# A change to a kernel

A Trainium2 kernel in raw Bass. Each change is traced through the code before it is run; then its result is given, and at the end why.

## The inputs

From the reference program:

~~~python
D_MODEL = 1024
BATCH = 1
SEQ = 1024
DEPTH = 2
DEC_BATCH = 8
DEC_SEQ = 1
PAST_LEN = 512
PAGE_SIZE = 128
N_A = DEPTH // 2
N_B = DEPTH - N_A
N_HEADS = 16
HEAD_DIM = D_MODEL // N_HEADS
CONV_W = 3
D_FF = -(-8 * D_MODEL // (3 * 256)) * 256
Q_BLOCK = 128
ALPHA = (2 * DEPTH) ** 0.25
BETA = (8 * DEPTH) ** -0.25
LN_EPS = 1e-5
ATTN_SCALE = HEAD_DIM ** -0.5
FORGET_BIAS = 3.0
kernel_name = "yoco_shortconv_fox_decoder_step"
_drawn_inputs = setup_inputs
def setup_inputs(seed: int = 0) -> dict:
    key = jax.random.key(seed)
    ks = jax.random.split(key, 20)
    n_pages = PAST_LEN // PAGE_SIZE
    n_used = DEC_BATCH * n_pages
    n_pool = (5 * n_used + 3) // 4
    def nrm(k, shape, s):
        return jax.random.normal(k, shape, jnp.float32) * s
    page_table = jax.random.permutation(ks[0], n_pool)[:n_used].reshape(DEC_BATCH, n_pages).astype(jnp.int32)
    d_inv = D_MODEL ** -0.5
    return {
        "x_prompt": nrm(ks[1], (BATCH, SEQ, D_MODEL), 1.0),
        "x_sample": nrm(ks[2], (DEC_BATCH, DEC_SEQ, D_MODEL), 1.0),
        "cache_k": nrm(ks[3], (n_pool, PAGE_SIZE, N_HEADS, HEAD_DIM), 1.0),
        "cache_v": nrm(ks[4], (n_pool, PAGE_SIZE, N_HEADS, HEAD_DIM), 1.0),
        "cache_logf": jax.nn.log_sigmoid(FORGET_BIAS + nrm(ks[5], (n_pool, PAGE_SIZE, N_HEADS), 1.0)),
        "state_conv": nrm(ks[6], (N_A, DEC_BATCH, CONV_W - 1, D_MODEL), 1.0),
        "page_table": page_table,
        "a_w_in": nrm(ks[7], (N_A, D_MODEL, 3 * D_MODEL), d_inv),
        "a_conv_w": nrm(ks[8], (N_A, CONV_W, D_MODEL), CONV_W ** -0.5),
        "a_w_out": nrm(ks[9], (N_A, D_MODEL, D_MODEL), BETA * d_inv),
        "b_w_q": nrm(ks[10], (N_B, D_MODEL, D_MODEL), d_inv),
        "b_w_o": nrm(ks[11], (N_B, D_MODEL, D_MODEL), BETA * d_inv),
        "kv_w": nrm(ks[12], (D_MODEL, 2 * D_MODEL), d_inv),
        "f_w": nrm(ks[13], (D_MODEL, N_HEADS), d_inv),
        "f_b": FORGET_BIAS + nrm(ks[14], (N_HEADS,), 0.1),
        "ffn_w_gu": nrm(ks[15], (DEPTH, D_MODEL, 2 * D_FF), d_inv),
        "ffn_w_down": nrm(ks[16], (DEPTH, D_FF, D_MODEL), BETA * D_FF ** -0.5),
        "ln_g": 1.0 + nrm(ks[17], (DEPTH, 2, D_MODEL), 0.02),
        "ln_b": nrm(ks[18], (DEPTH, 2, D_MODEL), 0.02),
    }
def setup_inputs(seed=0):
    import zlib
    import numpy as np
    out = dict(_drawn_inputs(seed))
    spreads = {}
    factors = {'cache_logf': 3.489}
    for name, (base, spread) in spreads.items():
        noise = np.random.default_rng([zlib.crc32(name.encode()), seed]).standard_normal(out[name].shape)
        drawn = base * np.exp(spread * noise) if base else spread * noise
        out[name] = __import__('jax').numpy.asarray(drawn.astype(out[name].dtype))
    for name, factor in factors.items():
        out[name] = (out[name] * factor).astype(out[name].dtype)
    return out
~~~

## The kernel

This version passes the check below. Parts that the changes do not touch are left out, as marked.

~~~python
from contextlib import ExitStack
import numpy as np
import concourse.bass as bass
from concourse import mybir
from concourse.alu_op_type import AluOpType as ALU
F32 = mybir.dt.float32
F32R = mybir.dt.float32r
BF16 = mybir.dt.bfloat16
I32 = mybir.dt.int32
ACT = mybir.ActivationFunctionType
AX = mybir.AxisListType.X
P = 128
# ... lines 13 to 17 left out
NCH = 3
# ... lines 19 to 28 left out
DEPTH = 2
# ... lines 30 to 66 left out
LN_COUNTS = {"r": 0, "mean": NCH, "cent": NCH * KB, "q": NCH * KB, "s2": 2 * NCH, "dsum": 3 * NCH, "rsb": 0,
# ... lines 68 to 77 left out
WQ = KH * P
NP = 2 * LAST
MULTS = 7
BANK_A, BANK_C, BANK_E = (3, 4), (5, 6), (0, 1)
M_N1K1, M_N1K2, M_S2, M_S1, M_S3, M_N2K2, M_S4 = range(MULTS)
# ... lines 83 to 85 left out
PAIR_COUNTS = {"wsum": 4 * NP, "whigh": MULTS * NP, "wlow": MULTS * NP, "made": 2 * MULTS * NP, "saved": 6 * NP,
               "formed": (GATED + FORMED) * LAST, "gate": 4 * LAST, "tsum": 4, "phigh": 4 + FG, "plow": 4 + FG, "whole": NCH}
# ... lines 88 to 94 left out
    def at(self, k, n):
        return self.sems[k], n + self.start[k]
# ... lines 97 to 114 left out
def build(nc, a):
    ctx = ExitStack()
    with ctx:
# ... lines 118 to 210 left out
        pair_w = []
        for q, (area, last) in enumerate(((sua, lo_ring[1]), (sxa, sxa))):
            at = area.at
            raw = area.put(f"pair_raw{q}", [P, 6 * WQ], F32)
# ... lines 215 to 219 left out
            place = {M_N1K1: 0, M_N1K2: 1, M_S3: 2, M_N2K2: 3, M_S1: 4, M_S2: 5}
            pair_w.append({"load": [raw[:, m * WCOLS:(m + 1) * WCOLS] for m in range(2)],
                           "raw": [raw[:, place[k] * WQ:(place[k] + 1) * WQ] if k in place else s4[0][:, :] for k in range(MULTS)],
# ... lines 223 to 256 left out
        ka.at = Z_END
# ... lines 258 to 334 left out
        full = [sem(f"full{c}") for c in range(NCH)]
# ... lines 336 to 348 left out
        ln = [Norm(ln_sems, i) for i in range(2 * DEPTH)]
# ... lines 350 to 370 left out
        at = {k: sem(f"at_{k}") for k in
              ("khi", "klo", "sfull", "sdr", "exp", "rinv", "rfull", "rcopy", "tfull", "pthi", "ptlo", "ofull", "ohalf", "osum", "odone")}
# ... lines 373 to 387 left out
        def _(sp):
            def load(n, off, src, freed, dst=None):
                s = off % WR
                if freed is not None:
                    done, count = freed
                    count = count if isinstance(count, int) else sp.to_reg(count)
# ... lines 394 to 399 left out
            def used(unit):
                return full[NCH - 1], unit - WR + 1
# ... lines 402 to 424 left out
            def load_ffn(l):
# ... lines 426 to 431 left out
                def after(done, count):
                    count = count if isinstance(count, int) else sp.to_reg(count)
                    apart(sp)
                    sp.wait_ge(done, count)
                def pair(i, q):
                    for m in range(2):
                        sp.dma_start(pair_w[q]["load"][m].rearrange("p (k n) -> p k n", k=KB),
# ... lines 439 to 449 left out
                for q in range(3):
                    gate_up(n0 + q, q // 2, q % 2, (full[q], g0))
                gate_up(n0 + 3, 1, 1, (full[0], g0 + 3))
                sp.wait_ge(*ln[2 * l].at("lo", NCH * KB // 2))
                sp.wait_ge(*ln[2 * l].at("lod", NCH * KB // 2))
                pair(0, 0)
                sp.wait_ge(*p.at("tsum", 4))
# ... lines 457 to 471 left out
                sp.wait_ge(*p.at("made", 2 * MULTS * (NP - 1) + 2 * (M_S2 + 1)))
# ... lines 473 to 498 left out
            def load_page(b, g, j):
                page = sp.value_load(pt[0:1, bass.ds(b * PPB + g, 1)], min_val=0, max_val=a["cache_k"].shape[0] - 1)
                used = sp.to_reg(PPB * b + g + 1) if not isinstance(b, int) else PPB * b + g + 1
# ... lines 502 to 508 left out
            def load_kvq(it, m, keys):
                freed, dst = used(g0 + 3 * it + m), None
                if isinstance(it, int) and it == 0:
                    if m < 2:
                        sp.wait_ge(w_hi, n0 + m - WR + 1)
                    freed = (None, prs[0].at("made", 2 * MULTS * NP), (full[0], g0 + 2))[m]
                    dst = (eraw[2][:, :], wraw[:, 0, :], None)[m]
                if isinstance(it, int) and it == 1 and m == 0:
                    freed = (full[NCH - 1], g0 + 2)
# ... lines 518 to 535 left out
            sp.wait_ge(*ln[1].at("lo", NCH * KB // 2))
            sp.wait_ge(*ln[1].at("lod", NCH * KB // 2))
# ... lines 538 to 581 left out
            sp.wait_ge(full[NCH - 1], UNITS["o"])
# ... lines 583 to 656 left out
        def _(pool):
# ... lines 658 to 679 left out
            def low_of(n, raw, hi, lo):
                pool.wait_ge(w_hi, n + 1)
                pool.tensor_tensor(lo, raw, f32(hi), ALU.subtract).then_inc(w_lo, 1)
# ... lines 683 to 685 left out
                low_of(n, eraw[j][:, :], ehi[j][:, :], elo[j][:, :])
            for j in range(3):
                low(j, j)
            with pool.Fori(1, KB) as m:
                for j in range(3):
                    low(3 * m + j, j)
            def ln_sum(i, m, final, c=None):
                s, p = ln[i], ln[i].pieces
                pool.wait_ge(*final)
                s1, xm = part(ln_s1[:, :], c), part(x32[:, m, :], c)
                if m == 1:
                    pool.tensor_tensor(s1, part(x32[:, 0, :], c), xm, ALU.add).then_inc(s["s1"], 1)
                else:
                    pool.wait_ge(*s.at("s1", p.total(m - 1, c)))
                    pool.tensor_tensor(s1, s1, xm, ALU.add).then_inc(s["s1"], 1)
            def ln_squares_sum(i, c):
                s = ln[i]
                cols = slice(c * CH, (c + 1) * CH)
                pool.wait_ge(*s.at("q", c * KB + 4))
                pool.tensor_tensor(ln_qa[:, 0:2, cols], ln_qa[:, 0:2, cols], ln_qa[:, 2:4, cols], ALU.add).then_inc(s["s2"], 1)
                pool.wait_ge(*s.at("s2", 2 * c + 1))
                pool.tensor_tensor(sl(ln_qa[:, 0, :], c), sl(ln_qa[:, 0, :], c), sl(ln_qa[:, 1, :], c), ALU.add).then_inc(s["s2"], 1)
            def ln_low(i, c, a, b):
                s = ln[i]
                for m in range(a + a % 2, b, 2):
                    j = c * KB + m
                    pool.wait_ge(*s.at("hi", j + 1))
                    pool.tensor_tensor(sl(xl[:, m, :], c), ln_t[:, j % 6, :] if i == 1 else sl(x32[:, m, :], c),
                                       f32(sl(xh[:, m, :], c)), ALU.subtract).then_inc(s["lo"], 1)
            def odd_whole(l, c):
                pool.wait_ge(*ln[2 * l].at("lod", (c + 1) * KB // 2))
                cols = slice(c * CH, (c + 1) * CH)
                pool.tensor_tensor(x32[:, 1:KB:2, cols], f32(xh[:, 1:KB:2, cols]), f32(xl[:, 1:KB:2, cols]),
                                   ALU.add).then_inc(prs[l]["whole"], 1)
            def proj_low(stage, i):
                n, g0 = SLOTS[stage], UNITS[stage]
                def whole(m):
                    return ln[i].at("r", NCH * (m + 1)) if i == 0 else (free[NCH - 1], g0 + m + 1)
                def chunk(m, c):
                    u = m - CUT
                    return ln[i].at("r", NCH * CUT + (KB - CUT) * c + u + 1) if i == 0 else (free[u], g0 + CUT + c + 1)
                for m in range(CUT - 1):
                    low(n + m + WR, n + m + WR)
                    ln_sum(i, m + 1, whole(m + 1))
                ln_sum(i, CUT, chunk(CUT, 0), 0)
                low(n + CUT - 1 + WR, n + CUT - 1 + WR)
                for m in range(CUT + 1, KB):
                    ln_sum(i, m, chunk(m, 0), 0)
                ln_squares_sum(i, 0)
                for m in range(CUT, KB):
                    ln_sum(i, m, chunk(m, 1), 1)
                ln_sum(i, CUT, chunk(CUT, 2), 2)
                ln_low(i, 0, 0, 2)
                low(n + KB, n + KB)
                ln_sum(i, CUT + 1, chunk(CUT + 1, 2), 2)
                ln_low(i, 0, 2, 6)
                low(n + KB + 1, n + KB + 1)
                for m in range(CUT + 2, KB):
# ... lines 744 to 752 stand in the diff
            def down_low(i, nxt=None):
                st = ffn[i // 2]
                def chunk(m, c):
                    return st.at("sum", DBANKS + (LAST - 1) * KB * NCH + c * KB + m + 1)
                for m in range(1, KB):
                    ln_sum(i, m, chunk(m, 0), 0)
                for m in range(1, KB):
                    ln_sum(i, m, chunk(m, 1), 1)
                    if m == 2:
                        ln_squares_sum(i, 0)
                    if nxt is not None and m == 5:
                        extra_low(nxt, 2)
                    if nxt is not None and m == 6:
                        low(nxt + 1, 0)
                for m in range(1, KB):
                    ln_sum(i, m, chunk(m, 2), 2)
                    if i == 1 and m in (2, 3, 4):
                        ln_low(i, 0, 2 * (m - 2), 2 * (m - 1))
                    if m == 4:
                        ln_squares_sum(i, 1)
                if i == 1:
                    ln_low(i, 0, 6, 8)
                    ln_low(i, 1, 0, 4)
                ln_squares_sum(i, 2)
            def ffn_low(l):
                n0 = SLOTS[f"ffn{l}"]
                p = prs[l]
                def pair(u, q):
                    for k in range(MULTS):
                        pool.wait_ge(*p.at("whigh", MULTS * u + k + 1))
                        if k == 0:
                            pool.wait_ge(*p.at("wsum", 4 * u + 4))
                        pool.tensor_tensor(pair_w[q]["lo"][k], pair_w[q]["raw"][k], f32(pair_hi[k][:, :]),
                                           ALU.subtract).then_inc(p["wlow"], 1)
                low(n0 + 3, n0 + 3)
                pair(0, 0)
                pool.wait_ge(*p.at("phigh", 3))
                pool.tensor_tensor(tl[T_3][:, :, :], traw[T_3][:, :, :], f32(th[T_3][:, :, :]), ALU.subtract).then_inc(p["whole"], 1)
                with pool.Fori(0, LAST - 1) as i:
                    pair(2 * i + 1, 1)
                    pair(2 * i + 2, 0)
                pair(NP - 1, 1)
                for grp in range(FG - 1):
                    n = n0 + 4 + 2 * grp
                    for d in range(2):
                        if grp % 2:
                            low_of(n + d, wraw[:, 1 + d, :], whi[:, 1 + d, :], wlo[:, 1 + d, :])
                        else:
                            low_of(n + d, even_raw[d][:, :], even_hi[d][:, :], even_lo[d][:, :])
                n = n0 + 4 + 2 * (FG - 1)
                extra_low(n, 0)
                for half in range(2):
                    cols = slice(half * 512, half * 512 + 512)
                    low_of(n + 1 + half, eraw[1][:, cols], ehi[1][:, cols], elo[1][:, cols])
            for j in range(3):
                low(SLOTS["out"] + j, SLOTS["out"] + j)
            proj_low("out", 0)
            ffn_low(0)
# ... lines 811 to 823 left out
            def store_k(it, j):
                ready = pool.to_reg(2 * it + j + 1) if not isinstance(it, int) else 2 * it + j + 1
# ... lines 826 to 828 left out
            def store_vtok(it):
                ready = pool.to_reg(2 * it + 4) if not isinstance(it, int) else 2 * it + 4
# ... lines 831 to 833 left out
            def store_vst(it):
                ready = pool.to_reg(2 * it + 4) if not isinstance(it, int) else 2 * it + 4
# ... lines 836 to 842 left out
            def store_ktok(it, j):
                x = 2 * it + j - KB
                ready = pool.to_reg(2 * x + 4) if not isinstance(it, int) else 2 * x + 4
# ... lines 846 to 880 left out
            def k_split(b, e):
                loaded = pool.to_reg(16 * 5 * (b + e)) if not isinstance(b, int) else 16 * 5 * (b + e)
# ... lines 883 to 886 left out
                pool.tensor_tensor(kl[e][:, :], kd[e][:, :], f32(kh[e][:, :]), ALU.subtract).then_inc(at["klo"], 1)
            def sample_values(b, g):
# ... lines 889 to 891 left out
                loaded = pool.to_reg(32 * b + 16 * (g // 2 + 1)) if not isinstance(b, int) else 32 * b + 16 * (g // 2 + 1)
                taken = pool.to_reg(b + 1) if not isinstance(b, int) else b + 1
                added = pool.to_reg(PPB * b + g + 2) if not isinstance(b, int) else PPB * b + g + 2
                made = pool.to_reg((PPB - 1) * b + g) if not isinstance(b, int) else (PPB - 1) * b + g
# ... lines 896 to 909 left out
            def first_split():
# ... lines 911 to 914 left out
                pool.tensor_tensor(klf[:, :], kdf[:, :], f32(khf[:, :]), ALU.subtract).then_inc(at["klo"], 1)
# ... lines 916 to 930 left out
            def head_pair(b):
                sample_values(b, 0)
                if not isinstance(b, int):
# ... lines 934 to 943 left out
            def last_sum(st):
                e, j = st // STEPS, st % STEPS
                cols = slice(j * 2 * P, (j + 1) * 2 * P)
                pool.wait_ge(sm["o"], PPB * (KB - 1) + min(st + 2, PPB) + 2)
                if st:
                    pool.wait_ge(at["osum"], st)
                pool.wait_ge(at["ohalf"], st + 1)
                pool.tensor_tensor(ost[e * DH:(e + 1) * DH, cols], oe[e][0:DH, cols], otmp[:, st % 2, :], ALU.add).then_inc(at["osum"], 1)
            sample_values(KB - 1, 0)
            sample_values(KB - 1, 1)
            for st in range(PAIR):
                last_sum(st)
# ... lines 956 to 962 left out
            s = ln[3]
# ... lines 964 to 967 left out
        def _(act):
            def high_of(n, raw, hi, rel):
# ... lines 970 to 972 left out
                act.activation(hi, raw, ACT.Copy).then_inc(w_hi, 1)
            def high(n, off, rel, r=None):
                s = off % WR
                use = (n - s) // WR + 1 if isinstance(n, int) else r
# ... lines 977 to 992 left out
            def conv_block(m):
                for c in range(NCH):
                    act.wait_ge(full[c], 3 * m + 1)
                    act.activation(sl(csb, c), ps[:, c, 0:CH], ACT.Copy).then_inc(free[c], 1)
                high(3 * m + 3, 0, (full[2], 3 * m + 1), r=m + 2)
                high(3 * m + 4, 1, (full[2], 3 * m + 2), r=m + 2)
# ... lines 999 to 1002 left out
                high(3 * m + 5, 2, (full[2], 3 * m + 3), r=m + 2)
            with act.Fori(0, KB) as m:
                conv_block(m)
            def ln_squares(i, c, a=0, b=KB):
                s = ln[i]
# ... lines 1008 to 1011 left out
            def ln_root(i, c):
                s = ln[i]
                act.wait_ge(*s.at("rstd", 6 * c + 1))
                act.activation(crs[:, c * BPC:(c + 1) * BPC], cvar[:, c * BPC:(c + 1) * BPC], ACT.Sqrt).then_inc(s["sd"], 1)
            def ln_out(i, c, a, b):
                s = ln[i]
# ... lines 1018 to 1032 left out
                    act.wait_ge(*s.at("y", j // 2 + 1))
                    act.activation(sl(xh[:, m, :], c), y, ACT.Copy).then_inc(s["hi"], 1)
            def proj(stage, i):
                n0, g0 = SLOTS[stage], UNITS[stage]
                for m in range(CUT):
                    high(n0 + m + WR, n0 + m + WR, (full[2], g0 + m + 1))
                n, freed = n0 + KB, g0 + KB
                ln_squares(i, 0)
                ln_root(i, 0)
                ln_squares(i, 1, 0, 4)
                ln_out(i, 0, 0, 2)
                high(n, n, (full[0], freed))
                ln_out(i, 0, 2, 5)
                high(n + 1, n + 1, (full[1], freed))
                ln_out(i, 0, 5, 8)
                ln_squares(i, 1, 4, 8)
                high(n + 2, n + 2, (full[2], freed))
            proj("out", 0)
            def ffn_act(l):
                st = f"ffn{l}"
                n0, g0 = SLOTS[st], UNITS[st]
                s, p = ffn[l], prs[l]
                def first_gate(c):
                    act.wait_ge(full[0], g0 + c + 1)
                    act.activation(silu[:, c, :], ps[:, 0, 0:CH], ACT.Silu).then_inc(free[0], 1)
                def second_gate(c):
                    act.wait_ge(full[2], g0 + c + 1)
                    act.wait_ge(free[1], g0 + c + 1)
                    act.activation(silu[:, c, :], ps[:, 2, 0:CH], ACT.Silu).then_inc(free[2], 1)
                def t_high(k):
                    act.wait_ge(*p.at("tsum", {T_1: 1, T_2: 2, T_4: 3, T_3: 4}[k]))
                    act.activation(th[k][:, :, :], traw[k][:, :, :], ACT.Copy).then_inc(p["phigh"], 1)
                def pair_high(u, i, q, k):
                    act.wait_ge(*p.at("ab"[q], 32 * (i + 1)))
                    if k in (M_S2, M_S1, M_S3, M_S4):
                        act.wait_ge(*p.at("wsum", 4 * u + {M_S1: 1, M_S3: 2, M_S2: 3, M_S4: 4}[k]))
                    if isinstance(u, int) and u == 0:
                        act.wait_ge(full[NCH - 1], g0 + 3)
                    else:
                        act.wait_ge(*p.at("made", 2 * MULTS * (u - 1) + 2 * (k + 1)))
                    act.activation(pair_hi[k][:, :], pair_w[q]["raw"][k], ACT.Copy).then_inc(p["whigh"], 1)
                def save_m1(u):
                    for h in range(2):
                        act.wait_ge(*p.at("made", 2 * MULTS * u + 2 * M_N1K1 + h + 1))
                        act.activation(m1_c[:, h, :], ps[:, BANK_A[h], 0:HC], ACT.Copy).then_inc(p["saved"], 1)
                def save_u2(u, taken):
                    for h in range(2):
                        act.wait_ge(*p.at("made", 2 * MULTS * u + 2 * M_S2 + h + 1))
                        act.wait_ge(*p.at("formed", taken + h))
                        act.activation(u2_c[:, h, :], ps[:, BANK_A[h], 0:HC], ACT.Copy).then_inc(p["saved"], 1)
                def save_u3(u):
                    for h in range(2):
                        act.wait_ge(*p.at("made", 2 * MULTS * u + 2 * M_S3 + h + 1))
                        act.activation(u3_c[:, h, :], ps[:, BANK_A[h], 0:HC], ACT.Copy).then_inc(p["saved"], 1)
                def gate(i, k):
                    n, t = ((0, 0), (1, 1), (1, 0), (0, 1))[k]
                    act.wait_ge(*p.at("formed", (GATED + FORMED) * i + 2 * k + 2))
                    part = gates[:, n, t * HALF:(t + 1) * HALF]
# ... lines 1091 to 1096 stand in the diff
                            act.wait_ge(free[c], g0 + 4)
                        t_high(T_3)
                        act.wait_ge(*p.at("zout", 16))
                        t_high(T_4)
                    else:
                        pair_high(u, i, 0, M_N2K2)
                        pair_high(u, i, 0, M_S4)
                    save_u2(u, (GATED + FORMED) * i - FORMED + 9)
                    for k in range(M_S3):
                        pair_high(u + 1, i, 1, k)
                        if k == 1:
                            gate(i, 0)
                    save_u3(u)
                    pair_high(u + 1, i, 1, M_S3)
                    gate(i, 1)
                def up_pair(i, last=False):
                    u = 2 * i + 1
                    save_m1(u)
                    gate(i, 2)
                    gate(i, 3)
                    pair_high(u, i, 1, M_N2K2)
                    pair_high(u, i, 1, M_S4)
                    save_u2(u, (GATED + FORMED) * i + 7)
                    if not last:
                        for k in range(M_S3):
                            pair_high(u + 1, i + 1, 0, k)
                    save_u3(u)
                    if not last:
                        pair_high(u + 1, i + 1, 0, M_S3)
                def z_high(grp):
                    k = 2 if grp == FG - 3 else grp % 2
                    act.wait_ge(*p.at(f"z{k}", 16 if k == 2 else 16 * ((5 if grp == FG - 1 else grp // 2 + 1))))
                    dst = xh[:, 6:8, :] if k == 2 else zh[:, 2 * k:2 * k + 2, :]
                    act.activation(dst, zraw[k][:, :, :], ACT.Copy).then_inc(p["phigh"], 1)
                def down_pair(grp):
                    n = n0 + 4 + 2 * grp
                    free_at = s.at("down", (grp - 1) * KB * NCH) if grp > 1 else p.at("made", 2 * MULTS * NP)
                    for d in range(2):
                        if grp % 2:
                            if grp == 1:
                                act.wait_ge(*p.at("formed", (GATED + FORMED) * LAST))
                            high_of(n + d, wraw[:, 1 + d, :], whi[:, 1 + d, :], free_at)
                        elif grp:
                            high_of(n + d, even_raw[d][:, :], even_hi[d][:, :], free_at)
                        else:
                            high_of(n + d, even_raw[d][:, :], even_hi[d][:, :],
                                    p.at("made", 2 * MULTS * (NP - 1) + d * 2 * (M_N1K2 + 1)))
                        if d == 0 and grp > 1:
                            z_high(grp)
                i = 2 * l
                first_gate(0)
                ln_root(i, 1)
                ln_squares(i, 2, 0, 4)
                ln_out(i, 1, 0, 3)
                ln_squares(i, 2, 4, 8)
                ln_out(i, 1, 3, 8)
                second_gate(0)
                ln_root(i, 2)
# ... lines 1155 to 1159 left out
                high(n0 + 3, n0 + 3, (full[0], g0 + 3))
# ... lines 1161 to 1204 left out
            def first_v(c):
                act.wait_ge(full[1], UNITS["f"] + c + 1)
                act.activation(sl(stage[0], c), ps[:, 1, 0:CH], ACT.Copy).then_inc(free[1], 1)
            def first_q(c):
                w = min(CH, TP - c * CH)
                act.wait_ge(full[2], UNITS["f"] + c + 1)
# ... lines 1211 to 1225 left out
            high(n0 + 2, n0 + 2, (full[0], g0 + 2))
# ... lines 1227 to 1234 left out
            def take(g, dst, col, m, scale, done):
                for c in range(NCH):
                    act.wait_ge(full[c], g + 1)
# ... lines 1238 to 1245 left out
            def take_q(it, j):
                g, x = g0 + 3 * it + 1 + j, 2 * it + j
                if j or not (isinstance(it, int) and it == 0):
                    act.wait_ge(kv["qdma"], 16 * x)
                for c in range(NCH):
                    w = min(CH, TP - c * CH)
                    act.wait_ge(full[c], g + 1)
# ... lines 1253 to 1256 left out
            def take_k(it, j):
                x = 2 * it + j - KB
                if not (isinstance(it, int) and it == KB // 2):
# ... lines 1260 to 1262 left out
            def v_tokens(it):
                if not (isinstance(it, int) and it == 0):
# ... lines 1265 to 1288 left out
            def k_tokens(it, j):
                x = 2 * it + j - KB
                if isinstance(it, int) and it == KB // 2:
# ... lines 1292 to 1295 left out
            def nxt_slots(it):
                g = g0 + 3 * it
                late = isinstance(it, int) and it == 0
                return lambda j: high(n0 + 3 * (it + 1) + j, n0 + j, (full[2], g + j + 1 + (late and j == 0)), r=use_of(n0, 3, it + 1, j))
# ... lines 1300 to 1405 left out
            s = ln[3]
# ... lines 1407 to 1424 left out
        def _(dve):
# ... lines 1426 to 1429 left out
            for i in range(TB):
                for half in range(2):
                    dve.wait_ge(in_hi, 2 * i + half + 1)
                    dve.tensor_tensor(xl[:, 4 * half:4 * half + 4, i * P:(i + 1) * P],
                                      ps[:, 2 * (i % 3) + half, :].rearrange("p (k t) -> p k t", k=4),
                                      f32(xh[:, 4 * half:4 * half + 4, i * P:(i + 1) * P]), ALU.subtract).then_inc(in_lo, 1)
            dve.wait_ge(in_hi, 2 * TB + 1)
            dve.tensor_tensor(xl[:, :, TP:T], ps[:, 2 * (TB % 3), 0:KB * NS].rearrange("p (k t) -> p k t", k=KB),
                              f32(xh[:, :, TP:T]), ALU.subtract).then_inc(in_lo, 1)
# ... lines 1439 to 1444 left out
            def conv_block(m):
                n = CONV_STEPS * m + 1
                dve.tensor_copy(cw[:, :], vec[:, bass.ds(m, 1), :].rearrange("p a r -> p (a r)")).then_inc(conv, 1)
                for c in range(NCH):
                    dve.wait_ge(full[c], 3 * m + 2)
# ... lines 1450 to 1469 left out
                for c in range(NCH + 1):
                    if c < NCH:
                        dve.wait_ge(full[c], 3 * m + 3)
# ... lines 1473 to 1475 left out
            def conv_low(m, c):
                dve.wait_ge(z_hi, 3 * m + c + 1)
                dve.tensor_tensor(zl[:, bass.ds(m, 1), c * CH:(c + 1) * CH].rearrange("p a t -> p (a t)"),
                                  sl(bz, c), f32(zh[:, bass.ds(m, 1), c * CH:(c + 1) * CH]).rearrange("p a t -> p (a t)"),
                                  ALU.subtract).then_inc(free[c], 1)
# ... lines 1481 to 1485 left out
            def ln_center(i, c, a=0, b=KB):
                s = ln[i]
                for m in range(a, b):
                    dve.wait_ge(*s.at("mean", c + 1))
                    xm = sl(x32[:, m, :], c)
                    dve.tensor_tensor(xm, xm, ps[:, s.mean[c], 0:CH], ALU.subtract).then_inc(s["cent"], 1)
            def ln_spread(i, c):
                s = ln[i]
# ... lines 1494 to 1496 left out
                dve.tensor_tensor(ln_qb[:, 0:2, cols], ln_qb[:, 0:2, cols], ln_qb[:, 2:4, cols], ALU.add).then_inc(s["dsum"], 1)
                dve.wait_ge(*s.at("dsum", 3 * c + 1))
                dve.tensor_tensor(total, total, sl(ln_qb[:, 1, :], c), ALU.add).then_inc(s["dsum"], 1)
                dve.wait_ge(*s.at("dsum", 3 * c + 2))
                dve.wait_ge(*s.at("s2", 2 * c + 2))
                dve.tensor_tensor(total, total, sl(ln_qa[:, 0, :], c), ALU.add).then_inc(s["dsum"], 1)
            def ln_eps(i, c):
                s = ln[i]
# ... lines 1505 to 1507 left out
            def ln_rstd(i, c):
                s = ln[i]
# ... lines 1510 to 1523 left out
            def ln_scale(i, c, blocks):
                s = ln[i]
# ... lines 1526 to 1539 left out
            def ln_odd(i, c, blocks):
                s = ln[i]
                for m in blocks:
                    j = c * KB + m
                    dve.wait_ge(*s.at("hi", j + 1))
                    dve.scalar_tensor_tensor(sl(xl[:, m, :], c), ln_t[:, j % 6, :], vec[:, m, R_B + i:R_B + i + 1],
                                             f32(sl(xh[:, m, :], c)), ALU.add, ALU.subtract).then_inc(s["lod"], 1)
# ... lines 1547 to 1555 left out
            def proj(stage, i, first):
                g0 = UNITS[stage]
                s = ln[i]
                for m in range(CUT):
                    for c in range(NCH):
                        dve.wait_ge(full[c], g0 + m + 1)
                        xm = sl(x32[:, m, :], c)
                        if first:
# ... lines 1564 to 1567 left out
                    for c in range(NCH):
                        xm = sl(x32[:, m, :], c)
                        dve.wait_ge(free[c], g0 + m + 1)
                        if first:
                            dve.scalar_tensor_tensor(xm, f32(sl(xl[:, m, :], c)), ALPHA, xm,
                                                     ALU.mult, ALU.add).then_inc(s["r"], 1)
                def take(m, c):
                    u = m - CUT
                    xm = sl(x32[:, m, :], c)
                    dve.wait_ge(full[u], g0 + CUT + c + 1)
                    if first:
# ... lines 1579 to 1613 left out
            def ffn_dve(l, i):
                g0 = UNITS[f"ffn{l}"]
                s, p = ffn[l], prs[l]
                def down_sum(grp, m, c, j):
                    first = isinstance(grp, int) and grp == 0
# ... lines 1619 to 1622 left out
                    if first:
# ... lines 1624 to 1627 left out
                def z_low(grp):
# ... lines 1629 to 1631 left out
                    dve.tensor_tensor(lo, zraw[k][:, :, :], f32(hi), ALU.subtract).then_inc(p["plow"], 1)
# ... lines 1633 to 1651 left out
                        dve.wait_ge(*s.at("res", KB))
                def last_down(grp):
                    def take(c, a, b):
                        for m in range(a, b):
                            j = c * KB + m
                            down_sum(grp, m, c, j)
                    def rows(a, b):
                        ln_scale(i, 0, range(a, b))
                    def odd(m):
                        if i == 1:
                            ln_odd(i, 0, range(m, m + 1))
                    take(0, 0, 8)
                    take(1, 0, 1)
                    ln_center(i, 0, 0, 3)
                    take(1, 1, 2)
                    ln_center(i, 0, 3, 6)
                    take(1, 2, 3)
                    ln_center(i, 0, 6, 8)
                    take(1, 3, 4)
                    ln_spread(i, 0)
                    take(1, 4, 6)
                    ln_eps(i, 0)
                    take(1, 6, 7)
                    ln_rstd(i, 0)
                    take(1, 7, 8)
                    take(2, 0, 1)
                    rows(0, 3)
                    ln_center(i, 1, 0, 2)
                    take(2, 1, 2)
                    rows(3, 5)
                    odd(1)
                    ln_center(i, 1, 2, 4)
                    take(2, 2, 3)
                    odd(3)
                    rows(5, 7)
                    ln_center(i, 1, 4, 6)
                    take(2, 3, 4)
                    odd(5)
                    rows(7, 8)
                    ln_center(i, 1, 6, 8)
                    take(2, 4, 5)
                    odd(7)
                    ln_spread(i, 1)
                    take(2, 5, 6)
                    ln_eps(i, 1)
                    ln_rstd(i, 1)
                    take(2, 6, 8)
                def first_product(c):
                    dve.wait_ge(full[1], g0 + c + 1)
                    dve.wait_ge(free[0], g0 + c + 1)
                    dve.tensor_tensor(sl(zfirst[:, 0, :], c), silu[:, c, :], ps[:, 1, 0:CH], ALU.mult).then_inc(free[1], 1)
                def second_product(c):
                    dve.wait_ge(full[c], g0 + 4)
                    dve.wait_ge(free[2], g0 + c + 1)
                    dve.tensor_tensor(sl(zfirst[:, 1, :], c), silu[:, c, :], ps[:, c, 0:CH], ALU.mult).then_inc(free[c], 1)
                def t_sum(k, a, b, op):
                    dve.tensor_tensor(traw[k][:, :, :], a, b, op).then_inc(p["tsum"], 1)
                def t_low(k, n):
# ... lines 1710 to 1726 stand in the diff
                        dve.wait_ge(*p.at("saved", 6 * u + {M_N1K2: 1, M_S4: 3, M_S3: 5, M_N2K2: 5}[mult] + h))
                        dve.tensor_tensor(dst[:, n, t * HALF + h * HC:t * HALF + (h + 1) * HC], a(h), b(h), ALU.add).then_inc(p["formed"], 1)
                def bank(banks):
                    return lambda h: ps[:, banks[h], 0:HC]
                def product(i, k):
                    n, t = ((0, 0), (1, 1), (1, 0), (0, 1))[k]
                    dve.wait_ge(*p.at("gate", 4 * i + k + 1))
                    dve.wait_ge(*p.at("formed", (GATED + FORMED) * i + GATED + 2 * k + 2 + (0, 0, 1, 2)[k]))
                    part = slice(t * HALF, (t + 1) * HALF)
                    dve.tensor_tensor(zout[:, n, part], zout[:, n, part], gates[:, n, part], ALU.mult).then_inc(p["formed"], 1)
                def pair(i, q, nxt):
                    u = 2 * i + q
                    dst = zout if q else gates
                    if q:
                        dve.wait_ge(*p.at("zout", 16 * (i + 1)))
                    form(u, dst, 0, 0, M_N1K2, lambda h: m1_c[:, h, :], bank(BANK_C))
                    if nxt is not None:
                        nxt()
                    form(u, dst, 1, 1, M_S3, lambda h: u3_c[:, h, :], bank(BANK_E))
                    if q:
                        product(i, 0)
                    form(u, dst, 1, 0, M_N2K2, lambda h: u3_c[:, h, :], bank(BANK_C))
                    if q:
                        product(i, 1)
                    form(u, dst, 0, 1, M_S4, lambda h: u2_c[:, h, :], bank(BANK_E))
                    if q:
                        product(i, 2)
                        product(i, 3)
                ln_eps(i - 1, 1)
                ln_center(i - 1, 2, 0, 2)
                ln_rstd(i - 1, 1)
                ln_center(i - 1, 2, 2, 4)
                first_product(0)
                ln_rows(i - 1, 1, lambda: ln_center(i - 1, 2, 4, 8))
                ln_spread(i - 1, 2)
                ln_eps(i - 1, 2)
                ln_rstd(i - 1, 2)
                ln_rows(i - 1, 2)
                first_product(1)
                cols = slice(2 * CH, T)
                dve.wait_ge(*ln[i - 1].at("lod", NCH * KB // 2))
                dve.tensor_tensor(x32[:, 1:KB:2, cols], f32(xh[:, 1:KB:2, cols]), f32(xl[:, 1:KB:2, cols]), ALU.add).then_inc(p["plow"], 1)
                dve.wait_ge(*ln[i - 1].at("y", NCH * KB // 2))
                dve.wait_ge(*p.at("whole", 2))
                dve.wait_ge(*p.at("plow", 1))
                x11, x12 = (x32[:, 0:KH, t * HALF:(t + 1) * HALF] for t in range(2))
                x21, x22 = (x32[:, KH:KB, t * HALF:(t + 1) * HALF] for t in range(2))
                t_sum(T_1, x12, x11, ALU.subtract)
                dve.wait_ge(*p.at("tsum", 1))
# ... lines 1776 to 1786 stand in the diff
                    weight_sums(1, 0, 1)
                    t_low(T_4, 4)
                def pairs(i, first=False, last=False):
                    pair(i, 0, first_next if first else lambda: weight_sums(2 * i + 1, i, 1))
                    pair(i, 1, None if last else lambda: weight_sums(2 * i + 2, i + 1, 0))
                pairs(0, True)
                with dve.Fori(1, LAST - 1) as it:
                    pairs(it)
                pair(LAST - 1, 0, lambda: weight_sums(NP - 1, LAST - 1, 1))
                pair(LAST - 1, 1, None)
                z_low(0)
                for grp in range(FG - 2):
                    down(grp)
                last_down(LAST - 1)
            ffn_dve(0, 1)
            def first_f(c):
                dve.wait_ge(full[0], UNITS["f"] + c + 1)
                dve.tensor_scalar(sl(fz, c), ps[0:H, 0, 0:CH], fb[:, 0:1], None, ALU.add).then_inc(free[0], 1)
            def first_q_low(c):
                w = min(CH, TP - c * CH)
                dve.wait_ge(kv["qh"], c + 1)
                dve.scalar_tensor_tensor(hl[:, 1, c * CH:c * CH + w], ps[:, 2, 0:w], -QSCALE, f32(hl[:, 0, c * CH:c * CH + w]),
                                         ALU.mult, ALU.subtract).then_inc(free[2], 1)
            def center_f():
                ln_center(1, 2)
                first_f(0)
            ln_rows(1, 1, center_f)
            ln_spread(1, 2)
            ln_eps(1, 2)
            ln_rstd(1, 2)
            first_q_low(0)
            ln_rows(1, 2)
            first_f(1)
            first_q_low(1)
            first_f(2)
            first_q_low(2)
            g0 = UNITS["kvq"]
            def residual(it):
                for m in (2 * it, 2 * it + 1):
                    dve.tensor_scalar(x32[:, m, :], f32(xh[:, m, :]), ALPHA, None, ALU.mult).then_inc(kv["res"], 1)
                    dve.wait_ge(kv["res"], 2 * m + 1)
                    dve.scalar_tensor_tensor(x32[:, m, :], f32(xl[:, m, :]), ALPHA, x32[:, m, :], ALU.mult, ALU.add).then_inc(kv["res"], 1)
            def score(b, g):
                made = dve.to_reg(PPB * b + g + 1)
                apart(dve)
                dve.wait_ge(sm["prod"], made)
                dve.tensor_reduce(sc[:, g, bass.ds(b * H, H)], kp[:, g, :].rearrange("p (h d) -> p h d", d=DH),
                                  AX, ALU.add).then_inc(sm["sc"], 1)
            def q_low(it, j):
                g, x = g0 + 3 * it + 1 + j, 2 * it + j
                for c in range(NCH):
                    w = min(CH, TP - c * CH)
                    dve.wait_ge(kv["qh"], NCH * x + c + 1)
                    dve.scalar_tensor_tensor(hl[:, 1, c * CH:c * CH + w], ps[:, c, 0:w], -QSCALE, f32(hl[:, 0, c * CH:c * CH + w]),
                                             ALU.mult, ALU.subtract).then_inc(free[c], 1)
            def v_low(it):
                for half in range(2):
                    dve.wait_ge(kv["vh"], 2 * it + half + 1)
                    for e in range(2):
                        low = dve.tensor_tensor(vst[:, e, 4 * half:4 * half + 4, 1, :],
                                                ps[:, 3 + half, :].rearrange("p (i e d) -> p e i d", i=4, e=2)[:, e],
                                                f32(vst[:, e, 4 * half:4 * half + 4, 0, :]), ALU.subtract)
# ... lines 1849 to 1855 left out
            def forget_first():
# ... lines 1857 to 1859 left out
                dve.scalar_tensor_tensor(fe[:, :], fw1[:, :], -1.0, fe[:, :], ALU.add, ALU.subtract).then_inc(kv["f"], 1)
# ... lines 1861 to 1863 left out
            def forget_rest():
# ... lines 1865 to 1868 left out
                dve.tensor_tensor(fz[:, :], fz[:, :], fl[:, :], ALU.subtract).then_inc(kv["f"], 1)
# ... lines 1870 to 1899 left out
            def maxima(b, st, t):
                s = PAIR * b + st
                j = st % STEPS
                scored = 2 * s + t + 1 if isinstance(s, int) else dve.to_reg(2 * s + t + 1)
# ... lines 1904 to 1931 left out
            dve.tensor_tensor(sst[:, :], sst[:, :], scm[:, :], ALU.subtract).then_inc(sm["soft"], 1)
# ... lines 1933 to 1948 left out
            def pt_low(b, st, g):
                tg = groups(st) + g
                dve.wait_ge(at["pthi"], groups(PAIR) * b + tg + 1)
                dve.tensor_tensor(ptl[st % 2][:, 4 * P * g:4 * P * g + turned(st, g)],
                                  ps[:, 4 + tg % 2, 0:turned(st, g)],
                                  f32(pth[st % 2][:, 4 * P * g:4 * P * g + turned(st, g)]),
                                  ALU.subtract).then_inc(at["ptlo"], 1)
            def o_scale(b, st):
                s = PAIR * b + st
                e, j = st // STEPS, st % STEPS
                spread = dve.to_reg(s + 1) if not isinstance(s, int) else s + 1
                summed = dve.to_reg(s + 1) if not isinstance(s, int) else s + 1
                stored_before = dve.to_reg(16 * (b + 1)) if not isinstance(b, int) else 16 * (b + 1)
# ... lines 1962 to 1978 left out
            def sample_sum(b):
                summed = dve.to_reg(b + 1) if not isinstance(b, int) else b + 1
# ... lines 1981 to 2000 left out
            def o_low(m, src):
                dve.wait_ge(o_hi, 2 * m + 2)
                dve.tensor_tensor(zl[:, m, TP:T], osm[:, m, :], f32(zh[:, m, TP:T]), ALU.subtract)
                dve.tensor_tensor(zl[:, m, 0:TP], src, f32(zh[:, m, 0:TP]), ALU.subtract).then_inc(o_lo, 1)
# ... lines 2005 to 2032 left out
        def _(pe):
# ... lines 2034 to 2037 left out
            def triple(n, g, mh, ml, after, ready=None, weights=None):
                if weights is None:
                    weights = [(whi[:, (n + u) % WR, :], wlo[:, (n + u) % WR, :], P) for u in range(NCH)]
                for c in range(NCH):
                    for u in range(NCH):
# ... lines 2043 to 2055 left out
                        mm.then_inc(full[u], 1)
                        for what in after.get((c, u), ()):
                            what()
            def ln_mean(i, c):
                s = ln[i]
                pe.wait_ge(*s.at("s1", s.pieces.total(KB - 1, c)))
                pe.matmul(ps[:, s.mean[c], 0:CH], mean_w[:, :], sl(ln_s1, c), start=True, stop=True).then_inc(s["mean"], 1)
            def ln_var(i, c):
                s = ln[i]
                pe.wait_ge(*s.at("dsum", 3 * c + 3))
# ... lines 2066 to 2071 left out
            def ln_bc(i, c):
                s = ln[i]
# ... lines 2074 to 2082 left out
            def unit(n, off, g, mh, ml, ready=None):
# ... lines 2084 to 2086 left out
                for c in range(NCH):
                    if not (isinstance(g, int) and g == 0):
# ... lines 2089 to 2094 left out
                    mm.then_inc(full[c], 1)
# ... lines 2096 to 2134 left out
            def ffn_pe(l):
# ... lines 2136 to 2138 left out
                sln = ln[2 * l]
# ... lines 2140 to 2144 left out
                def mult(q, k, bank, mh, ml, start):
                    wh, wl = pair_hi[k], pair_w[q]["lo"][k]
# ... lines 2147 to 2154 left out
                def pair(i, q):
# ... lines 2156 to 2158 left out
                    weights_split(u, M_N1K1)
                    for h in range(2):
                        pe.wait_ge(*p.at("saved", 6 * u - 1 + h))
                        mult(q, M_N1K1, BANK_A[h], block(xh, 0, 0, h), block(xl, 0, 0, h), True)
                    weights_split(u, M_N1K2)
                    for h in range(2):
                        pe.wait_ge(*p.at("formed", c_taken + h))
                        mult(q, M_N1K2, BANK_C[h], block(xh, KH, 0, h), block(xl, KH, 0, h), True)
                    weights_split(u, M_S2)
                    pe.wait_ge(*p.at("plow", 2))
                    for h in range(2):
                        pe.wait_ge(*p.at("saved", 6 * u + h + 1))
                        mult(q, M_S2, BANK_A[h], mixed(th[T_2], h), mixed(tl[T_2], h), False)
# ... lines 2172 to 2178 left out
                    weights_split(u, M_S3)
                    pe.wait_ge(*p.at("whole", 3))
                    for h in range(2):
                        pe.wait_ge(*p.at("saved", 6 * u + 2 + h + 1))
                        mult(q, M_S3, BANK_A[h], mixed(th[T_3], h), mixed(tl[T_3], h), False)
                    weights_split(u, M_N2K2)
                    pe.wait_ge(*p.at("plow", 4))
                    for h in range(2):
                        pe.wait_ge(*p.at("formed", before + h + 1))
                        mult(q, M_N2K2, BANK_C[h], mixed(th[T_4], h), mixed(tl[T_4], h), True)
                    weights_split(u, M_S4)
                    for h in range(2):
                        pe.wait_ge(*p.at("formed", before + 2 + h + 1))
                        mult(q, M_S4, BANK_E[h], block(xh, KH, 1, h), block(xl, KH, 1, h), False)
# ... lines 2193 to 2247 left out
            def ready_f(c, k):
                pe.wait_ge(*ln[1].at("lod" if k % 2 else "lo", (c * KB + k) // 2 + 1))
# ... lines 2250 to 2333 left out
            def scores(b, st, t):
# ... lines 2335 to 2342 left out
                if not (isinstance(b, int) and b == 0 and st == 0):
# ... lines 2344 to 2384 left out
            def inverse_rows(b, st):
                s, j = PAIR * b + st, st % STEPS
                pe.wait_ge(at["rinv"], s + 1)
                if not (isinstance(s, int) and s < 1):
# ... lines 2389 to 2435 left out
            def first_o(g):
# ... lines 2437 to 2440 left out
                for last in range(2):
                    for c in range(NCH):
# ... lines 2443 to 2449 left out
                        if last:
                            mm.then_inc(full[c], 1)
# ... lines 2452 to 2456 left out
            def out_rows(i):
                rows = P if i < TB else NS
                for half in range(2):
                    c = (i * P + rows - 1) // CH
                    if c < 2:
                        pe.wait_ge(*ln[3].at("y", KB * (c + 1)))
                    else:
                        pe.wait_ge(*ln[3].at("y", NCH * KB - len(TAIL)))
                        pe.wait_ge(*ln[3].at("lo", len(TAIL)))
# ... lines 2466 to 2476 left out
            pe.wait_ge(*ln[3].at("rstd", 6 * 2 + 1))
# ... lines 2478 to 2481 left out
def first_head(b, st):
    return isinstance(b, int) and b == 0 and st < STEPS
# ... lines 2484 to 2512 left out
~~~

## The check

Each version is built for the chip and then run in the instruction-level simulator with its race detector on. The run must end, and the outputs must be finite and agree with the reference within bounds. A version can fail by a data race, a semaphore race, a deadlock, NaN or inf, wrong values, a read of memory that it has not written, or a refusal by the build. The simulator fills memory that was never written with NaN and refuses most reads of bytes that still belong to an earlier tile. The race detector takes semaphore waits and drains, with what follows from them, as order. Queue order serves between TensorE's matmuls and transposes, except in the row-tile case below; on another engine it does not order a compute instruction's write after an earlier compute instruction's read, whatever the distance. It also counts as data races, when nothing orders them, two engines on one PSUM bank and 32-partition quadrant, reads included; two matmuls from different row tiles of one tiling mode into one bank and quadrant; and two Pool instructions in which different Q7 cores both read or both write the same 16 partitions, the cores being counted from each operand's start partition. A wait on an engine's compute instruction covers its earlier compute instructions. Most reads of SBUF or PSUM bytes last written under another tensor's name are refused, padding included.

## Change 1, to the kernel above

~~~diff
--- before.py
+++ after.py
@@ -744,9 +744,11 @@
                     ln_sum(i, m, chunk(m, 2), 2)
                 ln_low(i, 0, 6, 8)
                 ln_squares_sum(i, 1)
+                pool.wait_ge(*ln[i].at("dsum", 3 * 2))
                 low(n + KB + 2, n + KB + 2)
                 ln_squares_sum(i, 2)
                 ln_low(i, 1, 0, KB)
+                pool.wait_ge(*ln[i].at("dsum", 3 * NCH))
                 odd_whole(i // 2, 0)
                 odd_whole(i // 2, 1)
                 ln_low(i, 2, 0, KB)
@@ -1091,6 +1093,8 @@
                     act.activation(part, part, ACT.Silu).then_inc(p["gate"], 1)
                 def gate_pair(i, first=False):
                     u = 2 * i
+                    if first:
+                        act.wait_ge(*p.at("tsum", 4))
                     save_m1(u)
                     if first:
                         for c in range(NCH):
@@ -1710,17 +1714,20 @@
                     dve.wait_ge(*p.at("phigh", n))
                     dve.tensor_tensor(tl[k][:, :, :], traw[k][:, :, :], f32(th[k][:, :, :]), ALU.subtract).then_inc(p["plow"], 1)
                 def weight_sums(u, i, q):
+                    first_sums(u, i, q)
+                    last_sum(u, q)
+                def last_sum(u, q):
                     raw = pair_w[q]["raw"]
-                    n1k1, n1k2, n2k2, n2k1 = raw[M_N1K1], raw[M_N1K2], raw[M_N2K2], raw[M_S3]
+                    dve.wait_ge(*p.at("wsum", 4 * u + 3))
+                    dve.tensor_tensor(raw[M_S4], raw[M_N1K2], raw[M_S2], ALU.subtract).then_inc(p["wsum"], 1)
+                def first_sums(u, i, q):
+                    raw = pair_w[q]["raw"]
+                    n1k1, n2k2, n2k1 = raw[M_N1K1], raw[M_N2K2], raw[M_S3]
                     dve.wait_ge(*p.at("ab"[q], 32 * (i + 1)))
-                    if isinstance(u, int) and u == 0:
-                        dve.wait_ge(full[NCH - 1], g0 + 3)
                     dve.tensor_tensor(raw[M_S1], n2k1, n2k2, ALU.add).then_inc(p["wsum"], 1)
                     dve.wait_ge(*p.at("wsum", 4 * u + 1))
                     dve.tensor_tensor(raw[M_S3], n1k1, n2k1, ALU.subtract).then_inc(p["wsum"], 1)
                     dve.tensor_tensor(raw[M_S2], raw[M_S1], n1k1, ALU.subtract).then_inc(p["wsum"], 1)
-                    dve.wait_ge(*p.at("wsum", 4 * u + 3))
-                    dve.tensor_tensor(raw[M_S4], n1k2, raw[M_S2], ALU.subtract).then_inc(p["wsum"], 1)
                 def form(u, dst, n, t, mult, a, b):
                     for h in range(2):
                         dve.wait_ge(*p.at("made", 2 * MULTS * u + 2 * mult + h + 1))
@@ -1776,11 +1783,13 @@
                 t_sum(T_2, x22, traw[T_1][:, :, :], ALU.subtract)
                 dve.wait_ge(*p.at("tsum", 2))
                 t_sum(T_4, x21, traw[T_2][:, :, :], ALU.subtract)
+                first_sums(0, 0, 0)
                 first_product(2)
+                dve.wait_ge(full[NCH - 1], g0 + 3)
+                last_sum(0, 0)
                 t_low(T_2, 1)
                 t_sum(T_3, x22, x12, ALU.subtract)
                 t_low(T_1, 2)
-                weight_sums(0, 0, 0)
                 for c in range(NCH):
                     second_product(c)
                 def first_next():
~~~

### Trace

1. The hunks, in order.
- Pool `proj_low`: a wait on `dsum` at 6 goes before `low(n + KB + 2, ...)`.
- Pool `proj_low`: a wait on `dsum` at 9 goes before `odd_whole`.
- ACT `gate_pair(first=True)`: a wait on `tsum` 4 goes before `save_m1`, which writes `m1_c` from banks 3 and 4.
- DVE `weight_sums` is split. `first_sums` writes `raw[M_S1]`, `raw[M_S3]` and `raw[M_S2]`. `last_sum` writes `raw[M_S4]`. The `full[NCH - 1], g0 + 3` wait for u = 0 leaves the function.
- DVE prologue: `first_sums(0, 0, 0)` now stands before `first_product(2)`. The full wait and `last_sum(0, 0)` stand after it. The old `weight_sums(0, 0, 0)` after `t_low(T_1, 2)` goes.

2. Can Pool's wait for `dsum` 6 hang? The count comes from `ln_spread(i, 0)` and `ln_spread(i, 1)`, three increments each, and `LN_COUNTS` gives 3 * 3 = 9 per norm. The last sum of chunk 1 needs `s2` 4, and `ln_squares_sum(i, 1)` stands on Pool just before the new wait. The squares come from ACT, where `ln_squares(i, 1, 4, 8)` is issued before `high(n + 2, ...)`. That high part needs its weight load and `full[2]` at the end of the projection. `ffn_dve` opens with `ln_eps(i - 1, 1)`, so the spread of chunk 1 belongs to the earlier projection code on DVE. Pool has already done `ln_low(i, 0, ...)` completely. Nothing in the printed path to `dsum` 6 needs the low part of unit 2. `low` waited for `w_hi` n + KB + 3 in any case, which ACT gives after the chunk 1 squares. No cycle appears.

3. Can the wait for `dsum` 9 hang? DVE reaches `ln_spread(i - 1, 2)` after `first_product(0)` and `ln_rows(i - 1, 1)`. `first_product(0)` needs unit 1 at chunk 0, whose low weights are `low(n + KB + 1)`, already issued. The low parts of the even blocks in chunk 0 of x come from `ln_low(i, 0, ...)`, also issued. The spread needs `s2` 6, given by `ln_squares_sum(i, 2)` two lines above the wait. DVE asks for `whole` 2 only after `ln_rows(i - 1, 2)`, later than the spread. `ln_low(i, 2, ...)` on Pool serves chunk 2 for PE and SP and is not needed by the chunk 2 spread. The cycle does not close.

4. Does `first_sums(0, 0, 0)` before `first_product(2)` hang? It waits for `p.at("ab"[0], 32)`, the two loads of SP's `pair(0, 0)`. SP first passes `gate_up(n0 + 3, 1, 1, (full[0], g0 + 3))`, then `lo` 12 and `lod` 12.
- `full[0]` at g0 + 3 is unit 0 on chunk 2 (`first_gate(c)` waits for g0 + c + 1).
- PE reaches it after units 0 to 2 on chunk 1. Bank 0 comes free from `first_gate(1)`. Bank 1 on chunk 1 needs `first_product(0)`. Bank 2 on chunk 1 needs `second_gate(0)`, which needs `free[1]` g0 + 1, again `first_product(0)`.
- All of these precede the new call on DVE, as does `first_product(1)`.
- `lod` 12 was already waited for by DVE before the x32 sum. `lo` 12 follows on Pool from `ln_low(i, 2)`, which needs ACT's chunk 2 output.

`first_product(2)` is needed only for unit 1's bank afterwards (unit 3 on chunk 1) and for `second_gate(2)`. SP needs neither, so the wait is satisfiable.

5. Does `last_sum` hang? `full[2]` at g0 + 3 is unit 2 on chunk 2. Bank 2 must be freed by `second_gate(1)`, which needs `free[1]` at g0 + 2, from `first_product(1)`. The wait for `wsum` 3 is met by the three sums above it. It closes.

6. Does ACT's wait for `tsum` 4 hang? DVE now runs `first_product(2)`, the full wait, `last_sum`, `t_low(T_2, 1)`, then T_3. `t_low(T_2, 1)` needs `phigh` 1. `gate_pair` itself makes only T_3 and T_4, so the first two high parts come earlier on ACT; their exact place is in left-out lines. T_3's sum needs nothing from `save_m1`. After the wait, `t_high(T_3)` would need `tsum` 4 anyway. No new cycle.

7. Do the sums themselves stay ordered? WQ is 512 columns, and the two loads of WCOLS columns bring the four quarters in places 0 to 3. S1 and S2 lie in places 4 and 5, S4 in `s4[0]`. S1 = N2K1 + N2K2. Then `wsum` 1 is awaited before S3 overwrites N2K1 and before S2 reads S1. S4 reads S2 after `wsum` 3. The numbering 1, 2, 3, 4 is unchanged, and ACT asks for `{M_S1: 1, M_S3: 2, M_S2: 3, M_S4: 4}`. Arithmetic is the same. For u >= 1 the instruction sequence is identical, since the removed wait applied only to integer 0. The operands are two fp32 SBUF tensors as before.

8. The removed wait: what do the early writes to `pair_raw0` meet? They no longer follow the last read of units 1 and 2 on chunk 2. SP's loads into the same tile already run with only `full[0]` g0 + 3, `lo` 12 and `lod` 12 behind them, and the new writes wait for those loads. Pool's earlier work is covered through `lo`, ACT's LN work through `hi` and `lo`, and PE's mean and variance reads through values DVE has consumed. `s4[0]` and the hi tiles keep their waits: `last_sum` follows the full wait, and `pair_high` has its own. Whether places 4 and 5 touch `silu` or a ring slot rests on left-out allocation lines, which stay unguessed.

9. What order did the late `weight_sums` give others? Pool's first low part waits for `wsum` 4, and PE's first product waits for Pool, so `made` 1 used to imply T_3's sum and `t_low(T_1)`. Now `wsum` 4 comes before `t_low(T_2)`, T_3 and `t_low(T_1)`.
- `save_m1(0)` would be free of T_3's reads of x32; the added `tsum` 4 restores exactly that.
- `first_product(2)` is still before `wsum` 4, so Pool's low writes stay behind the `silu` read.
- `t_low(T_1)` is no longer before `m1_c`. It reads `traw[T_1]` and `th[T_1]`, and an overlap with `m1_c` is not visible.
- PE's M_S2 waits for `plow` 2, which is `t_low(T_2)`, unchanged.

10. PSUM. PE's first pair product writes banks 3 and 4. DVE's late prologue reads use banks 0 to 2, so starting the pair earlier meets no such read. The M_S1 product uses banks 0 and 1 behind left-out waits. Previously too the second products followed `wsum` 4, so this change does not remove their order. Bank order closes on that point.

11. Weighing. The five semaphore paths terminate and the sums are the same values. The riskiest new access is the DVE write of S1 and S2 before `first_product(2)` and before `full[2]` g0 + 3. The line that supports it is `dve.wait_ge(*p.at("ab"[q], 32 * (i + 1)))`, behind SP's `lo` and `lod` waits. The second risk, `m1_c` over x32, is closed by the new `tsum` wait. What remains is a hidden overlap, which would be a data race. The forecast is a pass.

Verdict before the run: it passes the check (chance of passing: 72 in 100).

### Result

The version passed the check. It also gave the right result on a Trainium2 chip.

## Why change 1 passed

A near version failed with a data race:

~~~text
RaceCondition: Single-core race (core 0)
WRITE(m1_c_124) without proper synchronization with prior op READ(x32_49) which is DVE instruction #322, but this WRITE is only synchronized with DVE instructions through #320.
Prior Instruction I-5684 : DVE TensorTensor out=[dt.float32@traw3_140_set:[[2064, 128], [1, 2064]]] in=[dt.float32@x32_49_set+4644:[[8256, 128], [1032, 4], [1, 516]], dt.float32@x32_49_set+516:[[8256, 128], [1032, 4], [1, 516]]] op=AluOpType.subtract  update:S[pair_tsum]++1
[cut]
~~~

From that version to this one:

~~~diff
--- before.py
+++ after.py
@@ -1094,4 +1094,6 @@
                 def gate_pair(i, first=False):
                     u = 2 * i
+                    if first:
+                        act.wait_ge(*p.at("tsum", 4))
                     save_m1(u)
                     if first:
~~~

The easiest place to break was ACT's `save_m1(0)`, which writes `m1_c`. The near version's message shows that this write conflicts with a DVE read of `x32`. The named read has offsets 4644 and 516 and writes `traw3`, with `tsum` incremented. It is `t_sum(T_3, x22, x12, ALU.subtract)`, since 4 * 1032 + 516 = 4644.

`save_m1` waits only on `made`. PE's product needs Pool's `wlow`, and Pool's first low part waits for `wsum` 4. Before the change, `weight_sums(0, 0, 0)` stood after T_3's sum, so `wsum` 4 carried that read along. With `last_sum(0, 0)` ahead of `t_low(T_2, 1)` and T_3, the chain ends at `last_sum`. The message agrees: synchronized through #320, racing with #322, and two instructions lie from `last_sum` to T_3's sum.

The line `act.wait_ge(*p.at("tsum", 4))` before `save_m1(u)` closes it, because T_3 is the fourth `tsum` increment. It cannot hang: that sum needs nothing from `save_m1`, and `t_high(T_3)` asked for the same count afterwards. The deciding rule, from the stated check, is that a wait on an engine's compute instruction covers its earlier compute instructions, not its later ones.

The trace in hindsight. Step 9 decided it: it found that `made` 1 no longer implies T_3's sum and that `tsum` 4 restores this order. Step 6 showed the wait can be met.

Step 4 is false in "`first_product(2)` is needed only for unit 1's bank afterwards (unit 3 on chunk 1) and for `second_gate(2)`". It also fills chunk 2 of `zfirst`, and `gate_pair` waits for `free[1]` at g0 + 4, which counts three first products and one second product. SP's load still needs none of these.

Steps 6, 8, 9 and 10 rested partly on left-out lines: the place of the early high parts, the tile overlaps including `silu`, and the wait before the M_S1 product. The pass settles these doubts for the checker, and the near message confirms the conflict of `m1_c` with `x32`.

To carry over. When a semaphore increment is moved earlier on its engine, list the instructions it used to follow and check whether a write on another engine relied on that count, through a chain of waits, to stay behind their reads.
